# A change to a kernel

A Trainium2 kernel in raw Bass. Each change is traced through the code before it is run; then its result is given, and at the end why.

## The inputs

From the reference program:

~~~python
D_MODEL = 2048
BATCH = 1
SEQ = 512
DEPTH = 1
GRID_W = 64
CTX_LEN = 256
Q_BLOCK = 128
HEAD_DIM = 128
BRANCH_W = 512
N_BRANCHES = 4
MIX_W = N_BRANCHES * BRANCH_W
A_HEADS = 4
A_KV_HEADS = 2
B_HEADS = 4
NA_KH = 8
NA_KW = 16
C_HEADS = 4
C_KV_HEADS = 2
WINDOW = 128
D_HEADS = 4
MLA_KV_RANK = 512
MLA_NOPE = 128
MLA_ROPE = 64
MLA_V = 128
MLA_QK = MLA_NOPE + MLA_ROPE
ROPE_THETA = 10000.0
EPS = 1e-6
IN_SPLITS = (
    A_HEADS * HEAD_DIM, A_KV_HEADS * HEAD_DIM, A_KV_HEADS * HEAD_DIM, BRANCH_W,
    B_HEADS * HEAD_DIM, B_HEADS * HEAD_DIM, B_HEADS * HEAD_DIM, BRANCH_W,
    C_HEADS * HEAD_DIM, C_KV_HEADS * HEAD_DIM, C_KV_HEADS * HEAD_DIM, BRANCH_W,
    D_HEADS * MLA_QK, MLA_KV_RANK, MLA_ROPE, BRANCH_W,
)
IN_COLS = sum(IN_SPLITS)
DEPTH_2 = 2
POOL_WINDOWS = (2, 4, 8, 16)
POOL_GROUPS = len(POOL_WINDOWS)
POOL_WIDTH = D_MODEL // 2
POOL_GC = POOL_WIDTH // POOL_GROUPS
DSA_HEADS = 16
DSA_HEAD_DIM = 64
DSA_WIDTH = DSA_HEADS * DSA_HEAD_DIM
def setup_inputs(seed=0):
    out = dict(first_inputs(seed))
    for name, value in second_inputs(seed + 1).items():
        if name != "x":
            out[name + "_2"] = value
    return out
def setup_inputs(seed=0):
    import zlib
    import numpy as np
    out = dict(_drawn_inputs(seed))
    spreads = {}
    factors = {'ctx': 4.438,
     'norm_g': 8.0,
     'b_ada': 8.0,
     'a_q_g': 8.0,
     'a_k_g': 8.0,
     'b_q_g': 8.0,
     'b_k_g': 8.0,
     'b_rpb': 8.0,
     'c_q_g': 8.0,
     'c_k_g': 8.0,
     'c_sink': 8.0,
     'd_q_g': 8.0,
     'd_k_g': 8.0,
     'd_kv_g': 8.0,
     'd_w_uk': 7.342,
     'even_norm_2': 4.371,
     'even_pool_scale_2': 8.0,
     'even_q_gain_2': 8.0,
     'even_k_gain_2': 8.0,
     'odd_norm_2': 8.0,
     'odd_q_gain_2': 8.0,
     'odd_k_gain_2': 8.0,
     'odd_sinks_2': 50.979}
    for name, (base, spread) in spreads.items():
        noise = np.random.default_rng([zlib.crc32(name.encode()), seed]).standard_normal(out[name].shape)
        drawn = base * np.exp(spread * noise) if base else spread * noise
        out[name] = jnp.asarray(drawn.astype(out[name].dtype))
    for name, factor in factors.items():
        out[name] = (out[name] * factor).astype(out[name].dtype)
    return out
~~~

## The kernel

This version passes the check below. Parts that the changes do not touch are left out, as marked.

~~~python
from contextlib import ExitStack
import numpy as np
import concourse.bass as bass
from concourse import mybir
F32 = mybir.dt.float32
F32R = mybir.dt.float32r
ALU = mybir.AluOpType
ACT = mybir.ActivationFunctionType
AX = mybir.AxisListType.X
P = 128
D = 2048
KT = D // P
HALF = KT // 2
SEQ, CTX = 512, 256
TOK = SEQ + CTX
QT = SEQ // P
EPS = 1e-6
NEG = -1e30
GRID_W = 64
# ... lines 20 to 27 left out
DSA_HEADS = 16
NDIST = 640
# ... lines 30 to 50 left out
    half = np.arange(P) // 64
# ... lines 52 to 95 left out
        self.dst, self.j, self.width, self.layer = dst, j, width, layer
# ... lines 97 to 107 left out
class Links:
    def __init__(self, eng, sem):
        self.eng, self.sem, self.n = eng, sem, 0
    def done(self, ins):
        ins.then_inc(self.sem, 1)
        self.n += 1
# ... lines 114 to 118 left out
def plan():
# ... lines 120 to 176 left out
    def after(kind, w, col, j, layer=0, dst=None, gain=None, hooks=(), rounds=0):
# ... lines 178 to 208 left out
    def mixer(m, c0, heads_kv, rotate):
# ... lines 210 to 212 left out
        values = lambda: [group("plain", "w_in", c0 + 512 + P * (heads_kv + j), n=TOK, j=j, dst="V",
                                width=P * heads_kv) for j in range(heads_kv)]
# ... lines 215 to 248 left out
    kn, vn, both = [], [], []
# ... lines 250 to 300 left out
DSA_UNITS = [(j, qt) for j in range(8) for qt in range(QT)]
# ... lines 302 to 312 left out
def build(nc, T, out):
    order, tail = plan()
    K1 = 1024
    base = 16512
    top = [0]
    def at(name, cols, off, dt=F32, rows=P):
        top[0] = max(top[0], off + 4 * cols)
        assert off + 4 * cols <= nc.sbuf_usable_end - base, name
        return nc.alloc_sbuf_tensor_at(name, [rows, cols], dt, offset=base + off)
# ... lines 322 to 338 left out
    IDENT, ONES, ONES64 = const("ident_sb", P), const("ones_sb", P), const("ones64_sb", P)
# ... lines 340 to 342 left out
    ADA = const("ada_sb", ADA_CALLS * 2)
# ... lines 344 to 349 left out
    IW = const("index_weight", QT * 16, high)
    BIAS = const("gate_bias", 8, high)
    Q, K = at("q_t", 4 * SEQ, 136 * K1), at("k_t", 4 * TOK, 144 * K1)
    V, VA = at("v_nat", 6 * 512, 156 * K1), at("v_nat_ac", 6 * 256, 150 * K1)
# ... lines 354 to 363 left out
    TB = [at(f"nbr_bias{s}", 14 * GRID_W, 193 * K1 + 3584 * s) for s in range(2)]
# ... lines 365 to 370 left out
    KD, VD = at("k_latent", 4 * TOK, 8 * K1), at("v_latent", 6 * 512, 20 * K1)
# ... lines 372 to 378 left out
    FIN = [at(f"final{s}", SEQ, 2 * s * K1) for s in range(2)]
    FOUT = [at(f"final_nat{s}", SEQ, (4 + 2 * s) * K1) for s in range(2)]
    RELB, ONEH = at("rel_bias_sb", BIAS_HEADS, 168 * K1, rows=NBUCKET), at("onehot_sb", NDIST, 168 * K1 + 256, rows=NBUCKET)
    DMASK = at("dist_mask_sb", NDIST + NDIST_W, 194 * K1, rows=BIAS_HEADS)
# ... lines 383 to 389 stand in the diff
    RL = [at(f"relu{s}", 2 * SEQ, (178 + 4 * s) * K1) for s in range(2)]
    PA = [at(f"pool_in{s}", SEQ, (178 + 2 * s) * K1) for s in range(2)]
    PS = [at(f"pool_sum{s}", SEQ, (182 + 2 * s) * K1) for s in range(2)]
    PL = [at(f"pooled{s}", SEQ, (186 + 2 * s) * K1) for s in range(4)]
# ... lines 394 to 401 stand in the diff
    V3 = at("v3_nat", QT * 256, 176 * K1)
    SQ3, RS3 = at("squares3", SEQ, 180 * K1), at("rstd3", SEQ, 182 * K1)
    SQH3, SQL3 = at("squares3_hi", SEQ, 184 * K1, F32R), at("squares3_lo", SEQ, 186 * K1, F32R)
    P3 = [at(f"p3_{s}", 4 * 257, 180 * K1 + 4128 * s) for s in range(3)]
    PT3 = at("p3_t", 2 * SEQ, 192 * K1 + 256)
    T3 = [at(f"win_bias{s}", 256, 196 * K1 + 256 + s * K1) for s in range(4)]
    DST = dict(Q=Q, K=K, V=V, GATE=GATE, KD=KD, Q2=Q2, Q3=Q3)
    xt_d = [nc.dram_tensor(f"x_t_dram{n}", [KT, P, SEQ], F32, kind="Internal").ap() for n in range(1, 3)]
    gb_d = nc.dram_tensor("gate_raw_dram", [4, P, SEQ], F32, kind="Internal").ap()
    ot_d = nc.dram_tensor("o_t_dram", [12, P, SEQ], F32, kind="Internal").ap()
    dt_d = nc.dram_tensor("dist_dram", [BIAS_HEADS, NDIST + NDIST_W], F32, kind="Internal").ap()
    dsa_d = nc.dram_tensor("dsa_bias_dram", [DSA_HEADS, P, NDIST], F32, kind="Internal").ap()
    swa_d = nc.dram_tensor("swa_bias_dram", [BIAS_HEADS, P, NDIST_W], F32, kind="Internal").ap()
    rpb_d = nc.dram_tensor("nbr_bias_dram", [GRID_W, RPB_FLAT], F32, kind="Internal").ap()
    with ExitStack() as ctx:
        ACC = ctx.enter_context(nc.psum_tensor("acc", [P, 2, 1024], F32))
        SSQ = ctx.enter_context(nc.psum_tensor("ssq", [P, 1024], F32))
        AUX = ctx.enter_context(nc.psum_tensor("aux", [P, 1024], F32))
        S = {n: ctx.enter_context(nc.semaphore(n)) for n in (
# ... lines 421 to 428 left out
            "copied", "fp32_done", "pad_clear", "pad_done", "dve_link", "pool_link",
            "s_ready", "neg_ready", "p_ready", "t_ready", "pt_ready", "o_ready", "on_ready", "turned", "out_done",
            "bias_ready", "o_hi", "o_lo", "od_hi", "od_lo",
            "taken", "xg_hi", "xg_lo", "sq_ready", "sum_done", "rstd_ready", "gated", "sq_made", "sq_low", "sq_summed", "std_made",
# ... lines 433 to 439 stand in the diff
                return
            eng.wait_ge(S[name], value)
        def release(eng, rule):
            if rule:
# ... lines 444 to 477 left out
        for n, (name, item) in enumerate(order):
            if name == "start":
                rest = [x for m, x in order[n:] if m == "run"]
                item["first"] = rest[0]["groups"][0]
                item["first"].primed = item["first"].whole = True
                for G, H in zip(item["blocks"], item["blocks"][1:] + [item["first"]]):
# ... lines 484 to 503 left out
        def acc(G, n=None):
            return ACC[:, G.cs, 0:(n or G.n)]
# ... lines 506 to 510 left out
        col = lambda name, j: COLS[:, bass.ds(COL[name] + j, 1)]
        cos, sin = ROPE_T[:, 0:SEQ], ROPE_T[:, SEQ:2 * SEQ]
        src_w = lambda name, c, n=P: T[name][:, bass.ds(c, n)].rearrange("(k p) c -> p k c", p=P)
        src_ada = lambda c, part: T["w_ada"][512 * part:512 * (part + 1), bass.ds(c, 512)].rearrange(
            "(k p) c -> p k c", p=P)
        tiles = lambda t, n, w=P: t[:, 0:n * w].rearrange("p (k c) -> p k c", c=w)
        src_block = lambda G: T["w_in"][512 * G.j:512 * (G.j + 1), bass.ds(G.src[1], 512)].rearrange(
            "(k p) c -> p k c", p=P)
        x_rows = lambda t: T["x"][0, t * P:(t + 1) * P, :] if t < QT else T["ctx"][0, (t - QT) * P:(t - QT + 1) * P, :]
        four = lambda b, t: tiles(X6, KT, TOK)[:, 4 * b:4 * b + 4, t * P:(t + 1) * P]
        bank = lambda b, n=512: ACC[:, b // 2, 512 * (b % 2):512 * (b % 2) + n]
# ... lines 522 to 532 left out
        def _(sp):
            def start(item):
                for t, name in ((COLS, "cols"), (IDENT, "ident"), (FOLD, "fold")):
                    sp.dma_start(t[:], T[name]).then_inc(S["loaded"], 16)
                for t in range(6):
                    sp.dma_start(ktile(XNAT, t, D), x_rows(t)).then_inc(S[f"xi{t}"], 16)
                def ada(chunk, parts=range(4)):
                    for s in parts:
                        if chunk:
                            sp.wait_ge(S["ada_mm"], 4 * (chunk - 1) + s + 1)
                        sp.dma_start(tiles(ktile(ADAR, s, KT * P), 4, 512), src_ada(CHUNK[chunk] * P, s))\
                          .then_inc(S[f"ada{s}"], 16)
                def weights(G):
                    release(sp, G.raw_free)
                    sp.dma_start(tiles(RAW[G.rs], 4, 512), src_block(G)).then_inc(S[f"raw{G.rs}"], 16)
# ... lines 548 to 551 left out
                sp.dma_start(RELB[:], T["rel_bias_2"]).then_inc(S["rb_in"], 16)
                sp.dma_start(ONEH[:], T["onehot"]).then_inc(S["rb_in"], 16)
                sp.dma_start(DMASK[:], T["dist_mask"]).then_inc(S["rb_in"], 16)
                ada(1)
                weights(blocks[1])
                for t, name in ((ONES, "ones"), (ONES64, "ones64"), (SWAP_A, "swap_a"), (SWAP_D, "swap_d"),
                                (ROPE_T, "rope_a"), (INVC, "inv_count"), (MASKS, "masks")):
                    sp.dma_start(t[:], T[name]).then_inc(S["loaded2"], 16)
                sp.wait_ge(S["rb_tab"], 2)
                sp.dma_start(dt_d, DTAB[:]).then_inc(S["rb_stored"], 16)
# ... lines 562 to 564 left out
                sp.wait_ge(S["rb_stored"], 16)
                sp.dma_start(rpb_d, bass.AP(T["rpb"].tensor, 0, [[0, GRID_W], [1, RPB_FLAT]]))\
                  .then_inc(S["nbr_spread"], 16)
            def step(G, prev, prev2):
                if not G.src:
                    return
                release(sp, G.raw_free)
                raw, sem = RAW[G.rs], S[f"raw{G.rs}"]
                name, c = G.src
                if G.kind in ("kn", "vn"):
                    sp.dma_start(tiles(raw, 4, 512), T[name].rearrange("(k p) c -> p k c", p=P)).then_inc(sem, 16)
                elif G.kind in ("qr", "kr"):
                    for b, cc in enumerate(c if G.kind == "qr" else (c, c)):
                        sp.dma_start(tiles(raw, KT)[:, :, 64 * b:64 * b + 64], src_w(name, cc, 64)).then_inc(sem, 16)
                else:
                    sp.dma_start(tiles(raw, KT), src_w(name, c)).then_inc(sem, 16)
                for g in G.gate_cols:
                    if g >= 2:
                        sp.wait_ge(S["gate_mm"], g - 1)
                    if g < 8:
                        sp.wait_ge(S["ada_mm"], 32)
                        piece = T["w_in"][512 * (g % 4):512 * (g % 4 + 1), bass.ds((A0 + 1024, B0 + 1536)[g // 4], 512)]\
                            .rearrange("(k p) c -> p k c", p=P)
                    else:
                        sp.wait_ge(S["out_done"], FIRST_U["b"] + 16)
                        piece = src_ada(GATE_COL * P + 512 * (g // 4 - 2), g % 4)
                    sp.dma_start(tiles(GADA[g % 2], 4, 512), piece).then_inc(S[f"ga{g % 2}"], 16)
            step.eng = sp
            def diagonal(h, tables, width, ring):
                w = tables.shape[2]
                sp.dma_start(ring[h % 4][:], bass.AP(tables.tensor, h * P * w + P - 1, [[w - 1, P], [1, width]]))\
                  .then_inc(S[f"tb{h % 4}"], 16)
            def late(item):
                for G in item["groups"]:
                    release(sp, G.raw_free)
                    raw, sem = RAW[G.rs], S[f"raw{G.rs}"]
                    name, c = G.src
                    if G.kind == "ikw":
                        for a, cc, n in ((0, E_IK, 64), (64, E_IW, 16), (80, E_IK, 48)):
                            sp.dma_start(tiles(raw, KT)[:, :, a:a + n], src_w(name, cc, n)).then_inc(sem, 16)
                    else:
                        sp.dma_start(tiles(raw, KT), src_w(name, c)).then_inc(sem, 16)
                    if G.kind in ("wout", "final") and G.j == 1:
                        sp.wait_ge(S["half_done"], 2 * (G.g - 1))
                        if G.layer == 0:
                            for k in range(KT):
                                sp.dma_start(tiles(ktile(X, k, SEQ), QT), T["x"][0, :, k * P:(k + 1) * P]
                                             .rearrange("(t p) c -> p t c", p=P)).then_inc(S[f"xl{k // 4}"], 16)
                        else:
                            sp.wait_ge(S["x_saved"], 256 * G.layer)
                            for b in range(4):
                                sp.dma_start(tiles(X, KT, SEQ)[:, 4 * b:4 * b + 4],
                                             xt_d[G.layer - 1][4 * b:4 * b + 4].rearrange("k p t -> p k t"))\
                                  .then_inc(S[f"xl{b}"], 16)
                    if G.kind == "silu" and G.hooks and G.hooks[0][1] == "dsa":
                        j = G.j - 8
                        if j == 0:
                            sp.wait_ge(S["dist_spread"], 32)
                            sp.wait_ge(S["pooled"], 8)
                            sp.wait_ge(S["pool_mm"], 4)
                        if j >= 2:
                            sp.wait_ge(S["d_max"], 8 * (j - 1))
                        diagonal(2 * j, dsa_d, SEQ, TR)
                        diagonal(2 * j + 1, dsa_d, SEQ, TR)
                    if G.kind == "silu" and G.layer == 2:
                        if G.j == 0:
                            sp.wait_ge(S["taken"], G.t - KT)
                        if G.j >= 2:
                            sp.wait_ge(S["w_max"], 8 * (G.j - 1))
                        diagonal(2 * G.j, swa_d, 256, T3)
                        diagonal(2 * G.j + 1, swa_d, 256, T3)
            walk(step, lambda *a: None, dict(start=start, late=late))
        @block.scalar
        def _(act):
            A = nc.scalar
            def start(item):
# ... lines 641 to 648 left out
                for t in range(6):
# ... lines 650 to 654 left out
                    A.activation(RI[:, t:t + 1], SM[:, t:t + 1], ACT.Sqrt, bias=EPS_T[:], scale=1.0 / D)\
# ... lines 656 to 667 left out
                def scaled_hi(c):
# ... lines 669 to 671 left out
                    for k in range(4 * c, 4 * c + 4):
                        A.activation(lat(H1H, k), lat(X6, k), ACT.Identity,
                                     scale=ADA[:, 2 * (KT + k):2 * (KT + k) + 1]).then_inc(S["hs_hi"], 1)
# ... lines 675 to 679 left out
                def context(c):
                    act.wait_ge(S["ada_cols"], 5 + c)
                    for k in range(4 * c, 4 * c + 4):
                        A.activation(ctxt(X6, k), ctxt(X6, k), ACT.Identity, bias=ADA[:, 2 * k + 1:2 * k + 2],
                                     scale=ADA[:, 2 * (KT + k) + 1:2 * (KT + k) + 2]).then_inc(S["hc_ready"], 1)
# ... lines 685 to 806 left out
            def attend(item):
# ... lines 808 to 818 left out
                def exp(n):
                    u = U0 + n
                    nk = keys(m, n % 4)
# ... lines 822 to 853 left out
                for n in range(16):
                    u = U0 + n
                    nk = keys(m, n % 4)
                    act.wait_ge(S["t_ready"], u + 1)
                    need(act, "o_ready", u - 1)
                    A.activation(PTS[u % 2][:, 0:nk], SSQ[:, 0:nk], ACT.Copy).then_inc(S["pt_ready"], 1)
# ... lines 860 to 879 left out
            def index(s):
                j, qt = IDX_UNITS[s]
                nk = P * (qt + 1)
# ... lines 883 to 887 left out
            def dsa(s):
                if 3 <= s < 35:
                    u = s - 3
                    nk = P * (DSA_UNITS[u][1] + 1)
                    act.wait_ge(S["d_turned"], 2 * u + 1)
                    need(act, "d_out", u)
                    A.activation(PT2[:, 0:nk], SSQ[:, 0:nk], ACT.Copy).then_inc(S["d_pt0"], 1)
                if s >= 7 and s % 4 == 3:
                    j = (s - 7) // 4
                    act.wait_ge(S["d_fin"], 4 * j + 4)
                    A.activation(h3(1, 8 + j), ktile(OT, 8 + j, SEQ), ACT.Copy).then_inc(S["ot_hi"], 1)
                if s < 32:
                    j, qt = DSA_UNITS[s]
                    nk = P * (qt + 1)
                    for half in range(2):
                        c = 2 * (s % 8) + half
                        p = P2[qt][:, half * nk:half * nk + nk]
                        act.wait_ge(S["d_max"], 2 * s + half + 1)
                        e = A.activation(p, p, ACT.Exp, bias=LNG[:, c:c + 1], scale=-1.0, accum_out=LSM[:, c:c + 1])
                    e.then_inc(S["d_exp"], 1)
# ... lines 908 to 928 left out
            def late(item):
# ... lines 930 to 949 left out
                def post(G):
                    if G.kind == "silu":
                        act.wait_ge(S["taken"], G.t + 1)
                        if G.layer == 0 and G.j == 8:
                            act.wait_ge(S["sel_done"], 1)
# ... lines 955 to 1003 left out
        def _(pool):
            G_ = nc.gpsimd
            def start(item):
                G_.memset(CS[:], 0.0)
                G_.memset(EPS_T[:], EPS).then_inc(S["pool_link"], 1)
# ... lines 1009 to 1014 left out
            def lo(G, half):
                need(pool, "hi_done", 2 * G.g + half + 1)
                G_.tensor_tensor(WL[half][:], RAW[G.rs][:, half * HALF * P:(half + 1) * HALF * P],
                                 WH[half][:].bitcast(F32), ALU.subtract).then_inc(S["lo_done"], 1)
            def side(G):
                if G is None:
                    return
                if G.kind == "norm" and G.rotate:
                    need(pool, "xn_done", G.norm + 1)
                    if G.n > SEQ:
                        G_.tensor_copy(out_of(G)[:, SEQ:G.n], XN1[:, SEQ:G.n])
                    G_.tensor_tensor(out_of(G)[:, 0:SEQ], XN1[:, 0:SEQ], cos, ALU.mult).then_inc(S["cos_done"], 1)
            def step(G, prev, prev2):
# ... lines 1028 to 1035 left out
                if G.kind == "kn" and G.j == 0:
                    pool.wait_ge(S["half_done"], 2 * prev.g + 2)
                    G_.memset(QRP[:], 0.0).then_inc(S["pad_clear"], 1)
                if G.chore == "clear":
                    pool.wait_ge(S["out_done"], FIRST_U["b"] + 16)
                    G_.memset(CS[:], 0.0).then_inc(S["cond_clear"], 1)
            step.eng = pool
            def attend(item):
                m = item["mixer"]
                U0 = FIRST_U[m]
                if m == "b":
                    for h in range(4):
                        tb = TB[h % 2][:].rearrange("p (v c) -> p v c", c=GRID_W)
                        pool.wait_ge(S[f"nb{h % 2}"], 32 * (h // 2 + 1))
                        G_.tensor_tensor(tb, tb, COLM.unsqueeze(1).to_broadcast([P, 14, GRID_W]), ALU.add)\
                          .then_inc(S["bias_ready"], 1)
                if m == "d":
                    for half in range(2):
                        lo(tail[0], half)
                    for k in range(12):
                        pool.wait_ge(S["o_hi"], k + 1)
                        G_.tensor_tensor(ktile(OTL, k, SEQ), ktile(OT, k, SEQ), h3(0, k).bitcast(F32),
# ... lines 1058 to 1064 stand in the diff
                    nk, c = P * (qt + 1), 2 * (u % 8)
                    p = P2[qt][:].rearrange("p (h n) -> p h n", n=nk)
                    pool.wait_ge(S["d_inv"], u + 1)
                    G_.tensor_tensor(p, p, LRI[:, c:c + 2].unsqueeze(2).to_broadcast([P, 2, nk]), ALU.mult)\
                      .then_inc(S["d_norm"], 1)
            def swa(s):
                if 1 <= s <= 32:
                    u = s - 1
                    tp, c = SWA_UNITS[u][1], 4 * (u % 4)
                    pool.wait_ge(S["w_inv"], u + 1)
                    if tp == 0:
                        p = P3[u % 3][:].rearrange("p (h t n) -> p h t n", t=2, n=257)
                        r = LRI[:, c:c + 4].rearrange("p (h t) -> p h t", t=2)
                        own = p[:, :, 0, P:256]
                        G_.tensor_tensor(own, own, r[:, :, 0:1].to_broadcast([P, 2, P]), ALU.mult)
                        both = p[:, :, 1, 0:256]
                        e = G_.tensor_tensor(both, both, r[:, :, 1:2].to_broadcast([P, 2, 256]), ALU.mult)
                    else:
                        p = P3[u % 3][:].rearrange("p (s n) -> p s n", n=257)[:, :, 0:256]
                        e = G_.tensor_tensor(p, p, LRI[:, c:c + 4].unsqueeze(2).to_broadcast([P, 4, 256]), ALU.mult)
                    e.then_inc(S["w_norm"], 1)
            def late(item):
                unit = dict(index=lambda s: None, dsa=dsa, swa=swa)
                for G in item["groups"]:
# ... lines 1089 to 1097 left out
                    if G.kind in ("norm", "kvn"):
# ... lines 1099 to 1101 left out
                        G_.tensor_tensor(low[:], scratch(G)[0][:], high[:].bitcast(F32), ALU.subtract)\
                          .then_inc(S["sq_low"], 1)
                    if G.kind == "wout":
                        n = KT * G.layer + G.j
                        pool.wait_ge(S["sq_ready"], n + 1)
                        if G.j == 0:
                            G_.tensor_copy(SUMN[:], SQN[:]).then_inc(S["sum_done"], 1)
                        else:
                            pool.wait_ge(S["sum_done"], n)
                            G_.tensor_tensor(SUMN[:], SUMN[:], SQN[:], ALU.add).then_inc(S["sum_done"], 1)
# ... lines 1112 to 1115 left out
        def _(dve):
            Vv = nc.vector
            L = Links(dve, S["dve_link"])
            def start(item):
                dve.wait_ge(S["loaded"], 16 * 3)
                for name, d in (("a_q", HEAD), ("b_q", HEAD), ("c_q", HEAD), ("d_qn", 192), ("d_qr", 192),
                                ("e_q", 64), ("o_q", 64)):
                    c = COLS[:, COL[name]:COL[name] + 1]
                    L.done(Vv.tensor_scalar(c, c, float(d) ** -0.5, None, ALU.mult))
                c = COLS[:, COL["o_sink"]:COL["o_sink"] + 32]
                L.done(Vv.tensor_scalar(c, c, -1.0, None, ALU.mult))
                c = COLS[:, COL["b_ada"] + KT:COL["b_ada"] + 2 * KT]
                L.link(Vv.tensor_scalar(c, c, 1.0, None, ALU.add))
# ... lines 1129 to 1133 left out
                for t in range(6):
                    dve.wait_ge(S["x_root"], t + 1)
                    L.link(Vv.reciprocal(RI[:, t:t + 1], RI[:, t:t + 1]))
# ... lines 1137 to 1141 left out
                two = lambda name, first, n: COLS[:, COL[name] + first:COL[name] + first + n].unsqueeze(2)\
                    .to_broadcast([P, n, 2])
                def columns(n):
# ... lines 1145 to 1147 left out
                    e = Vv.tensor_tensor(to, SSQ[:, 768 + 8 * n:776 + 8 * n].rearrange("p (g b) -> p g b", b=2),
                                         two("b_ada", g, 4), ALU.add)
# ... lines 1150 to 1154 left out
                def dist_table():
                    dve.wait_ge(S["rb_in"], 48)
                    dve.wait_ge(S["rb_mm"], 1)
                    Vv.tensor_tensor(DTAB[:, 0:NDIST], SSQ[0:BIAS_HEADS, 0:NDIST], DMASK[:, 0:NDIST],
                                     ALU.add).then_inc(S["rb_tab"], 1)
                    Vv.tensor_tensor(DTAB[:, NDIST:NDIST + NDIST_W], SSQ[0:BIAS_HEADS, NDIST - NDIST_W:NDIST],
                                     DMASK[:, NDIST:NDIST + NDIST_W], ALU.add).then_inc(S["rb_tab"], 1)
# ... lines 1162 to 1168 left out
                def full(c):
                    dve.wait_ge(S["half_done"], 2 * item["blocks"][4 + c].g + 2)
                    for k in range(4 * c, 4 * c + 4):
                        Vv.tensor_tensor(lat(X6, k), lat(H1L, k).bitcast(F32), lat(H1H, k).bitcast(F32),
                                         ALU.add).then_inc(S["h_sum"], 1)
# ... lines 1174 to 1260 left out
            def rotate(G):
# ... lines 1262 to 1274 left out
                Vv.tensor_tensor(dst, dst, TMP, ALU.add).then_inc(S["rope_done"], 1)
# ... lines 1276 to 1300 left out
            def attend(item):
# ... lines 1302 to 1306 left out
                if m == "c":
                    dve.wait_ge(S["gate_turned"], 1)
                    n = 2 * KT
                    Vv.tensor_tensor(ADA[:, 4 * KT:6 * KT].rearrange("p (g b) -> p g b", b=2),
                                     AUX[:, 640:640 + n].rearrange("p (g b) -> p g b", b=2),
                                     COLS[:, COL["b_ada"] + 2 * KT:COL["b_ada"] + 3 * KT].unsqueeze(2)
                                     .to_broadcast([P, KT, 2]), ALU.add).then_inc(S["gate_taken"], 1)
                def maxima(n):
# ... lines 1315 to 1323 left out
                    if m == "b":
# ... lines 1325 to 1327 left out
                        lat, first = SEQ, NEG
# ... lines 1329 to 1333 left out
                    L.link(masked_max(s[:, lat:lat + CTX], ZERO, pb[:, lat:lat + CTX], MX[:, c:c + 1], c, (c + 4) % 8))
# ... lines 1335 to 1347 left out
                for n in range(16):
# ... lines 1349 to 1357 left out
                    if m == "c":
                        L.link(Vv.tensor_tensor(SM[:, c:c + 1], SM[:, c:c + 1], ES[:, c:c + 1], ALU.add))
                    L.link(Vv.reciprocal(RI[:, c:c + 1], SM[:, c:c + 1]))
# ... lines 1361 to 1369 left out
            def index(s):
                j, qt = IDX_UNITS[s]
                nk = P * (qt + 1)
                sc = IDX[:, qt * SEQ:qt * SEQ + nk]
                dve.wait_ge(S["i_relu"], s + 1)
                for half in range(2):
                    w = IW[:, qt * 16 + 2 * j + half:qt * 16 + 2 * j + half + 1]
                    r = RL[s % 2][:, half * 512:half * 512 + nk]
                    if j == 0 and half == 0:
                        e = Vv.tensor_scalar(sc, r, w, None, ALU.mult)
                    else:
                        if half:
                            dve.wait_ge(S["i_acc"], 2 * s + 1)
                        e = Vv.scalar_tensor_tensor(out=sc, in0=r, scalar=w, in1=sc, op0=ALU.mult, op1=ALU.add)
# ... lines 1384 to 1386 left out
            def topk_start():
                dve.wait_ge(S["i_acc"], 48)
                dve.wait_ge(S["tri_in"], 16)
                for t in range(3):
                    d = IDX[:, (t + 1) * SEQ + (t + 1) * P:(t + 1) * SEQ + (t + 2) * P]
                    L.done(Vv.tensor_tensor(d, d, TRI[:], ALU.add))
                L.wait()
                for t in range(3):
                    L.done(Vv.tensor_copy(wk[t], score[t]))
                L.wait()
            def topk_round():
                for t in range(3):
                    L.done(Vv.max(M8[:, 8 * t:8 * t + 8], wk[t]))
                L.wait()
                for t in range(3):
                    L.done(Vv.match_replace(wk[t], M8[:, 8 * t:8 * t + 8], wk[t], -3.0e38))
                L.wait()
            def topk_end():
                for t in range(3):
                    L.done(Vv.tensor_tensor(wk[t], wk[t], score[t], ALU.is_equal))
                L.wait()
                dve.wait_ge(S["pool_mm"], 4)
                for t in range(3):
                    e = Vv.tensor_scalar(SEL[:, t * SEQ:t * SEQ + P * (t + 2)], wk[t], NEG, None, ALU.mult)
                e.then_inc(S["sel_done"], 1)
# ... lines 1412 to 1415 left out
            def dsa(s):
                if 1 <= s <= 32:
                    c = 2 * ((s - 1) % 8)
                    dve.wait_ge(S["d_exp"], s)
                    Vv.reciprocal(LRI[:, c:c + 2], LSM[:, c:c + 2]).then_inc(S["d_inv"], 1)
                if s >= 4:
                    u = s - 4
                    j, qt = DSA_UNITS[u]
                    o = OT[:, (8 + j) * SEQ + qt * P:(8 + j) * SEQ + (qt + 1) * P]
                    dve.wait_ge(S["gated"], 8 + j + 1)
                    dve.wait_ge(S["d_out"], u + 1)
                    Vv.tensor_tensor(o, AUX[:, (u % 2) * 512:(u % 2) * 512 + P], o, ALU.mult).then_inc(S["d_fin"], 1)
                if s < 32:
                    j, qt = DSA_UNITS[s]
                    nk = P * (qt + 1)
# ... lines 1431 to 1440 stand in the diff
                    nk = P * (DSA_UNITS[u][1] + 1)
                    dve.wait_ge(S["d_turned"], 2 * u + 2)
                    need(dve, "d_out", u)
                    Vv.tensor_copy(PT2[:, 512:512 + nk], SSQ[:, 512:512 + nk]).then_inc(S["d_pt1"], 1)
# ... lines 1445 to 1447 left out
            def swa(s):
# ... lines 1449 to 1459 left out
                if s < 32:
# ... lines 1461 to 1466 left out
                    Vv.tensor_copy(p[:, :, :, 256], sink.unsqueeze(2).to_broadcast([P, 2, 2]))
                    for n in range(4):
                        tl, half = n // 2, n % 2
                        a, seg, slot = P if tp == tl == 0 else 0, 2 * half + tl, (2 * j + half) % 4
                        c = 4 * (s % 4) + seg
                        dve.wait_ge(S[f"tb{slot}"], 64 + 16 * (j // 2 + 1))
                        dve.wait_ge(S["w_scored"], 4 * s + 3 + half)
                        Vv.tensor_tensor_reduce(out=P3[s % 3][:, 257 * seg + a:257 * seg + 256],
                                                in0=ACC[:, half, 512 + 256 * tl + a:512 + 256 * tl + 256],
                                                in1=T3[slot][:, a:256], scale=-1.0, scalar=sink[:, half:half + 1],
                                                op0=ALU.add, op1=ALU.min, accum_out=LNG[:, c:c + 1])\
# ... lines 1478 to 1487 left out
            def late(item):
                unit = dict(index=index, dsa=dsa, swa=swa)
                def take(G):
                    k, a, j = G.kind, acc(G), G.j
                    dve.wait_ge(S["half_done"], 2 * G.g + 2)
                    if k == "wout":
                        x = ktile(X, j, SEQ)
                        dve.wait_ge(S[f"xl{j // 4}"], 64 + 16 * G.layer)
                        if G.layer == 0:
                            dve.wait_ge(S["x_here"], j + 1)
                            e = Vv.scalar_tensor_tensor(out=x, in0=a, scalar=ADA[:, 2 * (GATE_COL + j):2 * (GATE_COL + j) + 1],
                                                        in1=x, op0=ALU.mult, op1=ALU.add)
                        else:
                            e = Vv.tensor_tensor(x, a, x, ALU.add)
# ... lines 1502 to 1505 left out
                    if k == "final":
                        dve.wait_ge(S[f"xl{j // 4}"], 96)
                        need(dve, "fin_turned", j - 1)
                        Vv.tensor_tensor(FIN[G.js][:], a, ktile(X, j, SEQ), ALU.add).then_inc(S["taken"], 1)
# ... lines 1510 to 1526 left out
                def after(G):
# ... lines 1528 to 1530 left out
                    if k == "wout":
# ... lines 1532 to 1535 left out
                        Vv.scalar_tensor_tensor(out=ktile(H2L, G.j, SEQ), in0=ktile(X, G.j, SEQ), scalar=norm_gain(G),
                                                in1=ktile(H2H, G.j, SEQ).bitcast(F32), op0=ALU.mult,
                                                op1=ALU.subtract).then_inc(S["xg_lo"], 1)
                        if G.j == KT - 1:
                            dve.wait_ge(S["x_std"], 1 + G.layer)
# ... lines 1541 to 1547 stand in the diff
                    elif k == "pin":
                        pool_group(G)
                    elif k == "plain":
                        dve.wait_ge(S["y_turned"], 3 + G.j)
                        Vv.tensor_copy(tiles(V3, QT, 256)[:, :, G.j * P:(G.j + 1) * P], tiles(AUX, QT))\
# ... lines 1553 to 1557 left out
                    elif k in ("norm", "kvn"):
                        SQ, RS = scratch(G)
                        y = Y[G.y]
                        if k == "kvn":
                            dve.wait_ge(S["y_turned"], 2)
                            Vv.tensor_copy(V2[:], AUX[:, 0:QT * 64]).then_inc(S["y_copied"], 1)
# ... lines 1564 to 1582 left out
                def pool_group(G):
# ... lines 1584 to 1587 left out
                    for step_ in range(w + 1):
                        dst = PS[step_ % 2]
                        L.done(Vv.tensor_copy(dst[:, 0:n], src[:, 0:n]))
                        L.link(Vv.tensor_tensor(dst[:, n:SEQ], src[:, n:SEQ], src[:, 0:SEQ - n], ALU.add))
# ... lines 1592 to 1594 left out
                    L.link(Vv.tensor_tensor(src[:, 0:16], src[:, 0:16], INVC[:, 16 * w:16 * w + 16], ALU.mult))
# ... lines 1596 to 1636 left out
        def _(pe):
            M = nc.tensor
            def mm(out_, lhsT, rhs, start, stop):
                return M.matmul(out_, lhsT, rhs, start=start, stop=stop, skip_group_check=True)
            def turn(out_, in_, rows=slice(0, P)):
                return M.transpose(out_, in_, IDENT[rows, rows])
# ... lines 1643 to 1719 left out
            def first(G):
# ... lines 1721 to 1746 left out
            def second(G):
                if G is None:
                    return
                if G.rotate:
# ... lines 1751 to 1755 left out
                    mm(AUX[:, 0:SEQ], swap[:], src, True, True).then_inc(S["perm_done"], 1)
# ... lines 1757 to 1811 left out
            def flush(prev, prev2):
                first(prev)
                second(prev)
            def attend(item):
# ... lines 1816 to 1818 left out
                if m == "c":
                    pe.wait_ge(S["gate_row"], 6)
                    for g in range(KT):
                        e = mm(AUX[:, 640 + 2 * g:642 + 2 * g], GROW[:, g * P:(g + 1) * P], FOLD[:], True, True)
                    e.then_inc(S["gate_turned"], 1)
                    pe.wait_ge(S["gate_taken"], 1)
                vv, width = (VA, 256) if m in "ac" else (V if m == "b" else VD, 512)
# ... lines 1826 to 1828 left out
                def scores(n):
# ... lines 1830 to 1840 left out
                    for c, key, w in parts:
                        dst = ACC[:, u % 2, c:c + w]
                        e = mm(dst, q, kk[:, kv * TOK + key:kv * TOK + key + w], True, m != "d")
                        if m == "d":
                            e = mm(dst, QRP[:, h * SEQ + qt * P:h * SEQ + (qt + 1) * P],
# ... lines 1846 to 1854 left out
                for n in range(16):
# ... lines 1856 to 1870 left out
                    for b in range(nb):
                        tile = lat0 + b if b < nb - 2 else QT + b - (nb - 2)
                        e = mm(AUX[:, 0:P], PTS[u % 2][:, b * P:(b + 1) * P],
                               vv[:, tile * width + kv * P:tile * width + (kv + 1) * P], b == 0, b == nb - 1)
# ... lines 1875 to 1878 left out
            def index(s):
                j, qt = IDX_UNITS[s]
                nk = P * (qt + 1)
# ... lines 1882 to 1886 left out
                for half in range(2):
                    rows = slice(64 * half, 64 * half + 64)
                    mm((AUX, SSQ)[s % 2][:, 512 * half:512 * half + nk], IQ[rows, j * SEQ + qt * P:j * SEQ + (qt + 1) * P],
                       IK[rows, 0:nk], True, True).then_inc(S["i_scored"], 1)
            def dsa(s):
                if s >= 4:
                    u = s - 4
                    j, qt = DSA_UNITS[u]
                    pe.wait_ge(S["d_pt0"], u + 1)
                    pe.wait_ge(S["d_pt1"], u + 1)
                    need(pe, "d_fin", u - 1)
                    for b in range(qt + 1):
                        for half in range(2):
                            e = mm(AUX[64 * half:64 * half + 64, (u % 2) * 512:(u % 2) * 512 + P], V2[:, b * 64:b * 64 + 64],
                                   PT2[:, half * 512 + b * P:half * 512 + (b + 1) * P], b == 0, b == qt)
                    e.then_inc(S["d_out"], 1)
                if s < 32:
                    j, qt = DSA_UNITS[s]
                    nk = P * (qt + 1)
                    pe.wait_ge(S["normed"], 2 + j)
# ... lines 1907 to 1920 stand in the diff
                    nk = P * (qt + 1)
                    if u == 0:
                        pe.wait_ge(S["std_made"], 9)
                    pe.wait_ge(S["d_norm"], u + 1)
                    for half in range(2):
                        need(pe, f"d_pt{half}", u)
                        for b in range(qt + 1):
                            e = turn(SSQ[:, half * 512 + b * P:half * 512 + (b + 1) * P],
                                     P2[qt][:, half * nk + b * P:half * nk + (b + 1) * P])
                        e.then_inc(S["d_turned"], 1)
            def swa(s):
                if s >= 3:
# ... lines 1933 to 1939 left out
                    for tl in range(2):
                        t, at_ = 2 * tp + tl, (u % 2) * 512 + tl * P
                        for kb in (0, 1) if t else (1,):
                            for half in range(2):
                                e = mm(AUX[64 * half:64 * half + 64, at_:at_ + P],
# ... lines 1945 to 1948 left out
                if s < 32:
# ... lines 1950 to 1952 left out
                    for n in range(4):
# ... lines 1954 to 1956 left out
                        mm(ACC[:, half, 512 + 256 * tl + a:512 + 256 * tl + 256],
# ... lines 1958 to 1973 left out
            def late(item):
                unit = dict(index=index, dsa=dsa, swa=swa)
                def first(G):
                    k = G.kind
                    if k in ("norm", "kvn"):
# ... lines 1979 to 1981 left out
                        mm(SSQ[:, 0:SEQ], ONESR[:], high[:], True, False)
                        mm(SSQ[:, 0:SEQ], ONESR[:], low[:], False, True).then_inc(S["sq_summed"], 1)
                    if k == "kvn":
                        pe.wait_ge(S["py_done"], 8)
                        for t in range(QT):
                            e = turn(AUX[:, t * 64:(t + 1) * 64], Y[G.y][64:128, t * P:(t + 1) * P], slice(64, 128))
                        e.then_inc(S["y_turned"], 1)
                    if k == "ikw":
                        pe.wait_ge(S["taken"], G.t + 1)
                        for t in range(QT):
                            e = turn(AUX[:, t * 16:(t + 1) * 16], Y[G.y][64:80, t * P:(t + 1) * P], slice(64, 80))
                        e.then_inc(S["y_turned"], 1)
                    if k == "plain":
                        pe.wait_ge(S["taken"], G.t + 1)
                        need(pe, "y_copied", 2 + G.j)
                        for t in range(QT):
                            e = turn(AUX[:, t * P:(t + 1) * P], Y[G.y][:, t * P:(t + 1) * P])
                        e.then_inc(S["y_turned"], 1)
                    if k == "wout" and G.j == KT - 1:
                        pe.wait_ge(S["sum_done"], KT * (G.layer + 1))
                        mm(SSQ[:, 0:SEQ], ONES[:], SUMN[:], True, True).then_inc(S["x_total"], 1)
                    if k == "final":
                        final_turn(G)
                def final_turn(G):
                    pe.wait_ge(S["taken"], G.t + 1)
                    need(pe, "fin_copied", G.j - 1)
                    for t in range(QT):
# ... lines 2009 to 2076 left out
    for to, of in (("w_ada", "w_ada"), ("w_in", "w_in"), ("w_out", "w_out"), ("w_uk", "d_w_uk"), ("w_uv", "d_w_uv"),
                   ("even_w_in", "even_w_in_2"), ("even_w_out", "even_w_out_2"), ("pool_w", "even_pool_w_2"),
                   ("odd_w_in", "odd_w_in_2"), ("odd_w_out", "odd_w_out_2")):
# ... lines 2080 to 2104 left out
~~~

## The check

Each version is built for the chip and then run in the instruction-level simulator with its race detector on. The run must end, and the outputs must be finite and agree with the reference within bounds. A version can fail by a data race, a semaphore race, a deadlock, NaN or inf, wrong values, a read of memory that it has not written, or a refusal by the build. The simulator fills memory that was never written with NaN and refuses most reads of bytes that still belong to an earlier tile.

## Change 1, to the kernel above

~~~diff
--- before.py
+++ after.py
@@ -383,7 +383,7 @@
     DTAB = at("dist_table_sb", NDIST + NDIST_W, 198 * K1, rows=BIAS_HEADS)
     IQ, Q2 = at("iq_t", 8 * SEQ, 136 * K1), at("q2_t", 8 * SEQ, 152 * K1)
     K2, IK = at("k2_t", SEQ, 168 * K1), at("ik_t", SEQ, 170 * K1)
-    V2, IDR = at("v2_nat", QT * 64, 172 * K1), at("ident_r", P, 173 * K1, F32R)
+    V2 = at("v2_nat", QT * 64, 172 * K1)
     SQ2, RS2 = at("squares2", SEQ, 174 * K1), at("rstd2", SEQ, 176 * K1)
     SQH2, SQL2 = at("squares2_hi", SEQ, 194 * K1, F32R), at("squares2_lo", SEQ, 196 * K1, F32R)
     ONESR = at("ones64_r", P, 200 * K1 + 512, F32R)
@@ -394,8 +394,9 @@
     PW = at("pool_w_sb", 8 * 256, 144 * K1)
     TRI = at("tri_sb", P, 198 * K1)
     IDX, WK = at("index_score", QT * SEQ, 80 * K1), at("index_work", 3 * SEQ, 88 * K1)
-    SEL = at("select_mask", 3 * SEQ, 178 * K1, F32R)
+    SEL = at("select_mask", 3 * SEQ, 178 * K1)
     TR = [at(f"dist_bias{s}", SEQ, (184 + 2 * s) * K1) for s in range(4)]
+    TRB = at("dist_bias_all", 4 * SEQ, 184 * K1)
     PT2 = at("p2_t", 2 * SEQ, 192 * K1)
     P2 = [at(f"p2_{qt}", 2 * P * (qt + 1), off * K1) for qt, off in enumerate((196, 170, 197, 174))]
     Q3, K3 = at("q3_t", KT * SEQ, 136 * K1), at("k3_t", 4 * SEQ, 168 * K1)
@@ -433,7 +434,7 @@
             "rs_made", "normed", "y_turned", "y_copied", "pooled", "pool_mm", "py_done", "ot_hi", "ot_lo", "sel_done",
             "fin_turned", "fin_copied",
             "i_scored", "i_relu", "i_acc",
-            "d_scored", "d_max", "d_exp", "d_inv", "d_norm", "d_turned", "d_pt0", "d_pt1", "d_out", "d_fin",
+            "d_scored", "d_picked", "d_max", "d_exp", "d_inv", "d_norm", "d_turned", "d_pt0", "d_pt1", "d_out", "d_fin",
             "w_scored", "w_max", "w_exp", "w_inv", "w_norm", "w_turned", "w_pt0", "w_pt1", "w_out", "w_fin")}
         def need(eng, name, value):
             if isinstance(value, int) and value <= 0:
@@ -1058,7 +1059,25 @@
                                          ALU.subtract).then_inc(S["o_lo"], 1)
                     return
                 pool.wait_ge(S["out_done"], U0 + 16)
+            def pick(s):
+                j, qt = DSA_UNITS[s]
+                if qt == 0:
+                    return
+                nk = P * (qt + 1)
+                need(pool, "d_turned", 2 * (s - 4) + 2)
+                if s < 4:
+                    pool.wait_ge(S["sel_done"], 1)
+                for half in range(2):
+                    slot = (2 * j + half) % 4
+                    pool.wait_ge(S[f"tb{slot}"], 16 * (j // 2 + 1))
+                p = P2[qt][:].rearrange("p (h n) -> p h n", n=nk)
+                first = 2 * j % 4
+                both = TRB[:].rearrange("p (h n) -> p h n", n=SEQ)[:, first:first + 2, SEQ - nk:SEQ]
+                sel = SEL[:, (qt - 1) * SEQ:(qt - 1) * SEQ + nk].unsqueeze(1).to_broadcast([P, 2, nk])
+                G_.tensor_tensor(p, both, sel, ALU.add).then_inc(S["d_picked"], 1)
             def dsa(s):
+                if s + 1 < 32:
+                    pick(s + 1)
                 if 1 <= s <= 32:
                     u = s - 1
                     qt = DSA_UNITS[u][1]
@@ -1431,10 +1450,14 @@
                     need(dve, "d_turned", 2 * (s - 4) + 2)
                     for half in range(2):
                         c, slot = 2 * (s % 8) + half, (2 * j + half) % 4
-                        dve.wait_ge(S[f"tb{slot}"], 16 * (j // 2 + 1))
+                        p = P2[qt][:, half * nk:half * nk + nk]
+                        if qt:
+                            dve.wait_ge(S["d_picked"], 3 * j + qt)
+                        else:
+                            dve.wait_ge(S[f"tb{slot}"], 16 * (j // 2 + 1))
                         dve.wait_ge(S["d_scored"], 2 * s + half + 1)
-                        Vv.tensor_tensor_reduce(out=P2[qt][:, half * nk:half * nk + nk], in0=ACC[:, half, 512:512 + nk],
-                                                in1=TR[slot][:, SEQ - nk:SEQ], scale=-1.0, scalar=-NEG, op0=ALU.add,
+                        Vv.tensor_tensor_reduce(out=p, in0=ACC[:, half, 512:512 + nk],
+                                                in1=p if qt else TR[slot][:, SEQ - nk:SEQ], scale=-1.0, scalar=-NEG, op0=ALU.add,
                                                 op1=ALU.min, accum_out=LNG[:, c:c + 1]).then_inc(S["d_max"], 1)
                 if 3 <= s < 35:
                     u = s - 3
@@ -1541,7 +1564,6 @@
                             Vv.reciprocal(RSN[:], RSN[:]).then_inc(S["rstd_ready"], 1)
                     elif k == "ikw":
                         dve.wait_ge(S["y_turned"], 1)
-                        L.done(Vv.tensor_copy(IDR[:], IDENT[:]))
                         L.done(Vv.tensor_copy(ONESR[:], ONES64[:]))
                         Vv.tensor_scalar(IW[:], AUX[:, 0:64], 1.0 / 32, None, ALU.mult).then_inc(S["y_copied"], 1)
                         dve.wait_ge(S["y_copied"], 1)
@@ -1907,14 +1929,10 @@
                     need(pe, "d_max", 2 * s)
                     if s == 0:
                         pe.wait_ge(S["y_copied"], 2)
-                    if qt:
-                        pe.wait_ge(S["sel_done"], 1)
-                        for half in range(2):
-                            mm(ACC[:, half, 512:512 + nk], IDR[:], SEL[:, (qt - 1) * SEQ:(qt - 1) * SEQ + nk], True, False)
                     for half in range(2):
                         rows = slice(64 * half, 64 * half + 64)
                         mm(ACC[:, half, 512:512 + nk], Q2[rows, j * SEQ + qt * P:j * SEQ + (qt + 1) * P], K2[rows, 0:nk],
-                           qt == 0, True).then_inc(S["d_scored"], 1)
+                           True, True).then_inc(S["d_scored"], 1)
                 if 3 <= s < 35:
                     u = s - 3
                     qt = DSA_UNITS[u][1]
~~~

### Trace

1. The hunks in order.
 - Layout: `IDR` (173K, 512 bytes) is dropped; `V2` is unchanged.
 - Layout: `SEL` changes from F32R to F32 at 178K. `TRB` is added at 184K with 4*512 columns, over the four `TR` slots.
 - Semaphores: `d_picked` is added.
 - Pool: new `pick(s)` writes `P2[qt]` = bias + mask, called as `pick(s + 1)` at the head of `dsa(s)`.
 - DVE `dsa`: `in1` becomes `p` for qt > 0, with a `d_picked` wait in place of `tb`.
 - DVE `ikw`: the copy into `IDR` goes.
 - PE `dsa`: the mask matmuls and the `sel_done` wait go, and the score matmul has start True always.

2. Layout. `TR[s]` starts at 184K + 2K*s and has 512 fp32 columns, so it spans 184K to 192K in all. `TRB` has 2048 columns, 8 KiB, the same bytes. Viewed as `(h n)` with n=SEQ, h is the slot. `first = 2 * j % 4` is 0 for j=0 and 2 for j=1, so `first:first+2` covers slots (2j)%4 and (2j+1)%4, the ones `diagonal` fills. `SEQ - nk:SEQ` matches the old `TR[slot][:, SEQ - nk:SEQ]`. The bytes have a writer: the two DMAs. No growth in space results.

3. `IDR` removal. The printed readers were the mask matmul alone, which goes too. `L.done` counts through `self.n`, so one fewer link shifts its own later waits with it. Unprinted lines are not judged.

4. Operand legality of `pick`. Output `P2[qt]` is [P, 2*128*(qt+1)], viewed [P,2,nk]. `both` is [P,2,nk]; `sel` is [P,nk] broadcast to [P,2,nk]. For qt=1, nk=256 and SEL columns 0:256, which `topk_end` writes for t=0 with width `P * (t + 2)` = 256. For qt=3, columns 1024:1536 match t=2, width 512. All operands are SBUF, so the rule that GpSimd has no PSUM access (the Trainium skill, PSUM page) is kept. All are F32 now.

5. DVE operand. `tensor_tensor_reduce` takes one PSUM input (`ACC`) and `p` from SBUF, and writes `p`. Does in-place use break it? Output and `in1` are the same bytes at the same element positions, each read before its own write; it is not a shifted overlap. One PSUM tensor input is within the limit.

6. Count of `d_picked`. Picks run in unit order and skip qt=0. Unit 1 (j=0, qt=1): first pick, count 1 = 3*0+1. Unit 3: 3. Unit 5 (j=1, qt=1): 4 = 3+1. Unit 31 (j=7, qt=3): 24 = 21+3. `pick(s + 1)` is reached for s=0..30, so units 1..31. This needs Pool's `dsa` to be called from s=0; the hook call line is left out, but the function's guard `if 1 <= s <= 32` shows it is called outside the range it formerly used.

7. Is `P2[qt]` free when Pool writes it? For s >= 4, `need(pool, "d_turned", 2 * (s - 4) + 2)`: s=5 waits for 4, meaning units 0 and 1 are both turned, so PE has read unit 1's `P2[1]`. The exponent and the normalisation of unit 1 precede that turn through `d_inv` and `d_norm`. For unit 31 the wait is 56, units 0..27. Closed.

8. For s < 4 the only waits inside `pick` that guard the write are `sel_done` and `tb`. `P2[1]` at 170K covers `IK`, which PE reads in `index`. `topk_start` waits `i_acc` >= 48, each increment follows `i_relu`, which follows the PE scores, and `sel_done` comes later on DVE. Closed. `P2[2]` at 197K covers `SQL2` and `TRI`: `TRI` is read by DVE before `sel_done`; `SQL2` is written by Pool itself and read by PE norm sums. `P2[3]` at 174K covers `SQ2` and `RS2`, used by the norm groups. Are all nine norms over before `sel_done`? The plan lines are left out. The `silu` groups with j >= 8 host `dsa`, ACT's post for j=8 waits `sel_done`, and PE wants `std_made` 9 at u=0. These place the norms before the `dsa` groups, but not strictly before `sel_done`; a small doubt remains. On the printed lines no norm is shown after it.

9. Is the mask complete at `sel_done`? The increment sits on the last of three `tensor_scalar` writes. The Trainium skill calls the VectorE queue strict FIFO, and the DRAIN after each operation keeps the next from starting while the pipe is full. So the third's completion follows the first two's. `pick(1)` waits for it; later Pool reads follow in program order.

10. Bias slots. `pick` waits `tb` >= 16*(j//2+1) on both slots: j=2, 32. SP reloads j's slots after `d_max` >= 8*(j-1); for j=2 that is 8, units 0..3 complete. Each such `d_max` with qt > 0 follows `d_picked`, so Pool's reads of the old slots are done. The next increment of the same `tb` cannot precede that Pool wait either. No data or semaphore race.

11. Deadlock? Pool step s, say 10: `pick(11)` needs `d_turned` 16, unit 7, turned by PE at step 10. PE step 10 needs `d_max` 20 (units 0..9) and `d_norm` 8 (unit 7, Pool step 8). DVE unit 9 needs the pick made in Pool step 8. So nothing in PE step 10 waits for Pool step 10. Its output part needs `d_pt1` 7 for unit 6, made at DVE step 9. Then Pool normalises unit 9, needing `d_inv` 10 from DVE step 10, whose reciprocal comes first and needs `d_exp` 10 for unit 9. Closed.

12. The new edge is Pool step s on PE step s, where the old one reached PE step s-1 through `d_exp`. Could a weight split `lo` stand behind the hook on Pool while PE needs it before step s? The old dependence already ran inside a group between consecutive steps, so Pool's hooks had to follow what PE needs to reach that group's hooks. The exact interleaving is left out; a boundary between hook clusters is the residual risk. End: s=30 picks unit 31 with unit 27 turned at PE step 30, then steps 31 and 32 only normalise.

13. Start: `pick(1)` waits `sel_done`, from DVE's `topk_end`, which needs `pool_mm` and the rounds. DVE's old unit 1 already needed `sel_done` through PE, so `topk_end` stands before it on DVE.

14. PE's lost `sel_done` wait. Did it shield PSUM reuse? `SSQ` is first written at step 3 after `std_made` 9 and `d_norm` 1; Pool normalises unit 0 after `pick(1)`, hence after `sel_done` and all index reads. `AUX` outputs start at step 4, later still. `ACC` columns 512 on were already written at s=0 without that wait, and `need(pe, "d_max", 2 * s)` guards each reuse. With start True each half's single matmul clears its own bank and overwrites.

15. Values. Selected: `SEL` is -0 or 0, so p = bias, then score + bias. Unselected: bias + -1e30, at most -2e30 if the bias carries a like mask, finite; score vanishes and the exponent gives 0. Scale -1 and the minimum start 1e30 are unchanged.

16. Layer 2 reuses 178K to 192K. Pool's last reads precede `d_picked` 24, then DVE's last `d_max`, through which the later steps already passed.

17. Weighing: no fault follows from the printed lines. The riskiest new access is Pool's early write of `P2[qt]`, closed by `need(pool, "d_turned", 2 * (s - 4) + 2)` and, at first, by the `sel_done` wait. Residual risks are norm scratch under `P2[3]` (a race) and hook placement (a hang). The forecast is a pass.

Verdict before the run: it passes the check (chance of passing: 84 in 100).

### Result

The version read memory that it had not written, or went out of bounds.

~~~text
RuntimeError: Attempt to read data for sbuf tensor dist_bias_all_164 (id: 121) accessed memory that's potentially conflicting with
  - dist_bias0_160 (line 321, 
~~~

## Trying a fix

The message, cut after `(line 321, `, names a read through `dist_bias_all_164` (id 121) that meets `dist_bias0_160`. Line 321 belongs to the latter: it is the allocation return in `at`. `diagonal` loads each table through `TR[s]`, four tensors of 2K each from 184K to 192K. The added `TRB` is a fifth tensor over those bytes, and no printed line writes it. In `pick(1)`, `both` reads it after both `tb` waits, when the bytes belong to `dist_bias0` and `dist_bias1`. The waits order the data, not its ownership, so the added `TRB` allocation is the fault. Loads and both readers need one tensor. Making `TR` four column views of `TRB` supplies that in one place and keeps the single Pool addition over both halves. No other printed operand of the change has such an alias.

~~~diff
--- before.py
+++ after.py
@@ -396,6 +396,6 @@
     IDX, WK = at("index_score", QT * SEQ, 80 * K1), at("index_work", 3 * SEQ, 88 * K1)
     SEL = at("select_mask", 3 * SEQ, 178 * K1)
-    TR = [at(f"dist_bias{s}", SEQ, (184 + 2 * s) * K1) for s in range(4)]
     TRB = at("dist_bias_all", 4 * SEQ, 184 * K1)
+    TR = [TRB[:, s * SEQ:(s + 1) * SEQ] for s in range(4)]
     PT2 = at("p2_t", 2 * SEQ, 192 * K1)
     P2 = [at(f"p2_{qt}", 2 * P * (qt + 1), off * K1) for qt, off in enumerate((196, 170, 197, 174))]
~~~

The DMAs now write `dist_bias_all` itself, in the same bytes as before, and Pool and DVE read that tensor. No count or space total changes. `ring[h % 4][:]` and `TR[slot][:, SEQ - nk:SEQ]` become slices of a view, a form the kernel uses elsewhere. The fault stopped the run at an early pick, so the scratch under `P2[2]` and `P2[3]` or the hook order on Pool may still hide a race or a hang. A pass is likelier. Chance of passing: 80 in 100.

The patched version passed the check.

The run confirms that the refused read is gone and that Pool's early picks and their place in `dsa` raise no fault in the simulator; the patched version was not run on a chip. Addresses, transfers and waits are unchanged, so the patch mends ownership for the check alone and gives nothing up. The first try calls `TRB` "a fifth tensor over those bytes". It is the fifth for the bias: `PS[1]`, `PL` and `SQH3` also cover parts of 184K to 192K.

## Why change 1 failed

The rule that decides the case is the check's own: the simulator "refuses most reads of bytes that still belong to an earlier tile". Before the change, the DMAs filled `TR[slot]` and DVE read the same `TR[slot]`, so owner and reader agreed.

Only the checker objects. On a chip both names would give the same bytes, and `pick` waits on `tb` for both slots at `16 * (j // 2 + 1)`. The Trainium skill's DMA page says that the full increment of 16 means the data has landed.

The trace in hindsight. Step 2 went wrong. It said "The bytes have a writer: the two DMAs". It computed the overlap correctly but took a write under `TR` to serve a read under `TRB`. The check's statement on earlier tiles, beside the separate names, showed the refusal before the run. Step 17 then wrongly held that "no fault follows from the printed lines", and named the write of `P2[qt]` as the riskiest access.

Step 9 leans on the DRAIN. The Trainium skill's VectorE page calls it a start-to-start gap, "not a data-visibility fence", so it does not prove that the first two `SEL` writes have landed. The patch leaves those lines alone, and the check reported no race on them.

The residual doubts of step 17, norm scratch under `P2[3]` and a hang from hook placement, did not show in the patched version's run, which keeps `pick(s + 1)` at the head of Pool's `dsa`.

To carry over. When a change adds a second SBUF tensor over bytes already allocated, check that they are written under the new name before any read through it. To read several slots in one instruction under this checker, allocate one tensor and slice it for each writer.
